# A change to a kernel

A Trainium2 kernel in raw Bass. Each change is traced through the code before it is run; then its result is given, and at the end why.

## The inputs

From the reference program:

~~~python
D_MODEL = 1024
BATCH = 1
SEQ = 512
DEPTH = 2
CHUNK = 64
Q_BLOCK = 128
D_FF = 2816
EPS = 1e-6
ROPE_BASE = 10000.0
ROPE_DIM = 32
MLA_HEADS = 8
MLA_Q_RANK = 256
MLA_KV_RANK = 128
MLA_NOPE = 64
MLA_ROPE = ROPE_DIM
MLA_V = 64
GLA_HEADS = 4
GLA_DK = 32
GLA_DV = 64
GLA_GATE_RANK = 16
GLA_TAU = 16.0
RET_HEADS = 4
RET_DK = ROPE_DIM
RET_DV = 64
MLA_WIDTH = MLA_HEADS * MLA_V
GLA_WIDTH = GLA_HEADS * GLA_DV
RET_WIDTH = RET_HEADS * RET_DV
MIX_WIDTH = MLA_WIDTH + GLA_WIDTH + RET_WIDTH
IN_SPLITS = (
    MLA_Q_RANK, MLA_KV_RANK, MLA_ROPE,
    GLA_HEADS * GLA_DK, GLA_HEADS * GLA_DK, GLA_WIDTH,
    GLA_GATE_RANK, GLA_WIDTH,
    RET_HEADS * RET_DK, RET_HEADS * RET_DK, RET_WIDTH,
    RET_WIDTH,
)
D_IN = sum(IN_SPLITS)
kernel_name = "hybrid_mla_gla_retention_macaron"
_drawn_inputs = setup_inputs
def setup_inputs(seed: int = 0) -> dict:
    key = jax.random.key(seed)
    ks = jax.random.split(key, 24)
    f32 = jnp.float32
    nrm = lambda k, shape, fan_in: jax.random.normal(k, shape, f32) * (fan_in ** -0.5)
    gain = lambda k, n: 1.0 + 0.02 * jax.random.normal(k, (DEPTH, n), f32)
    x = jax.random.normal(ks[0], (BATCH, SEQ, D_MODEL), f32)
    offset = jax.random.randint(ks[1], (BATCH, 1), 0, SEQ, dtype=jnp.int32)
    positions = offset + jnp.arange(SEQ, dtype=jnp.int32)[None, :]
    return {
        "x": x,
        "positions": positions,
        "ffn1_pre_g": gain(ks[2], D_MODEL),
        "ffn1_post_g": gain(ks[3], D_MODEL),
        "ffn1_w_gate": nrm(ks[4], (DEPTH, D_MODEL, D_FF), D_MODEL),
        "ffn1_w_up": nrm(ks[5], (DEPTH, D_MODEL, D_FF), D_MODEL),
        "ffn1_w_down": nrm(ks[6], (DEPTH, D_FF, D_MODEL), D_FF),
        "mix_pre_g": gain(ks[7], D_MODEL),
        "mix_post_g": gain(ks[8], D_MODEL),
        "w_in": nrm(ks[9], (DEPTH, D_MODEL, D_IN), D_MODEL),
        "mla_q_norm_g": gain(ks[10], MLA_Q_RANK),
        "mla_w_q_up": nrm(ks[11], (DEPTH, MLA_Q_RANK, MLA_HEADS * (MLA_NOPE + MLA_ROPE)), MLA_Q_RANK),
        "mla_kv_norm_g": gain(ks[12], MLA_KV_RANK),
        "mla_w_kv_up": nrm(ks[13], (DEPTH, MLA_KV_RANK, MLA_HEADS * (MLA_NOPE + MLA_V)), MLA_KV_RANK),
        "gla_w_gate_up": nrm(ks[14], (DEPTH, GLA_GATE_RANK, GLA_HEADS * GLA_DK), GLA_GATE_RANK),
        "gla_b_gate": 0.1 * jax.random.normal(ks[15], (DEPTH, GLA_HEADS * GLA_DK), f32),
        "gla_norm_g": gain(ks[16], GLA_DV),
        "ret_norm_g": gain(ks[17], RET_DV),
        "w_out": nrm(ks[18], (DEPTH, MIX_WIDTH, D_MODEL), MIX_WIDTH),
        "ffn2_pre_g": gain(ks[19], D_MODEL),
        "ffn2_post_g": gain(ks[20], D_MODEL),
        "ffn2_w_gate": nrm(ks[21], (DEPTH, D_MODEL, D_FF), D_MODEL),
        "ffn2_w_up": nrm(ks[22], (DEPTH, D_MODEL, D_FF), D_MODEL),
        "ffn2_w_down": nrm(ks[23], (DEPTH, D_FF, D_MODEL), D_FF),
    }
def setup_inputs(seed=0):
    import zlib
    import numpy as np
    out = dict(_drawn_inputs(seed))
    spreads = {}
    factors = {'mla_q_norm_g': 8.0,
     'mla_kv_norm_g': 7.035,
     'gla_norm_g': 14.664,
     'ret_norm_g': 15.744,
     'ffn2_pre_g': 3.818,
     'ffn2_post_g': 5.538}
    for name, (base, spread) in spreads.items():
        noise = np.random.default_rng([zlib.crc32(name.encode()), seed]).standard_normal(out[name].shape)
        drawn = base * np.exp(spread * noise) if base else spread * noise
        out[name] = __import__('jax').numpy.asarray(drawn.astype(out[name].dtype))
    for name, factor in factors.items():
        out[name] = (out[name] * factor).astype(out[name].dtype)
    return out
~~~

## The kernel

This version passes the check below. Parts that the changes do not touch are left out, as marked.

~~~python
from contextlib import ExitStack
import concourse.bass as bass
from concourse import mybir
ALU = mybir.AluOpType
ACT = mybir.ActivationFunctionType
F32 = mybir.dt.float32
F32R = mybir.dt.float32r
I32 = mybir.dt.int32
AX_X = mybir.AxisListType.X
P = 128
SEQ = 512
D = 1024
DT = D // P
DEPTH = 2
FF = 2816
FT = FF // P
CHUNK = 64
NCHUNK = SEQ // CHUNK
BLK = SEQ // P
EPS = 1e-6
TAU = 16.0
HEADS = 8
NOPE, ROPE, DV = 64, 32, 64
# ... lines 24 to 26 left out
GV = GH * DV
GATE_RANK = 16
MASKED = -3.0e38
FFN_PAIRS = FT + FT // 2
IN_PAIRS, OUT_PAIRS = 8, 4
# ... lines 32 to 37 stand in the diff
G_Q, G_KV, G_GLA, G_RET = 48, 50, 51, 52
GAINS = 53
C_ID = 0
# ... lines 41 to 44 left out
C_QDEC = C_LOW + CHUNK
C_KDEC = C_QDEC + CHUNK
C_CDEC = C_KDEC + CHUNK
# ... lines 48 to 54 stand in the diff
C2 = 0.0019350051879882812
C3 = TWO_PI - C1 - C2
ROUND = 12582912.0
DVE_STEPS = 158
ACT_STEPS = 2
def hybrid_trunk(nc, x_in, positions, stream, gains_in, w_q_up, w_kv_up, w_gate_up, b_gate, consts, out):
    ctx = ExitStack()
    with ctx:
        def sb(name, shape, dt=F32, stack=ctx):
            return stack.enter_context(nc.sbuf_tensor(name, shape, dt))
        per_layer, ahead = {}, {}
        def sem(name, times, before=0):
            made = ctx.enter_context(nc.semaphore(name))
            per_layer[made], ahead[made] = times, before
            return made
        def counter(layer):
            def due(semaphore, n):
                return layer * per_layer[semaphore] + n + ahead[semaphore]
            return due
        ps = ctx.enter_context(nc.psum_tensor("ps", [P, 8, 512], F32))
        x = sb("x", [P, DT, SEQ])
        xH = sb("xH", [P, DT, SEQ], F32R)
        xL = sb("xL", [P, DT, SEQ], F32R)
        raw = sb("raw", [P, 2, 2 * SLAB])
# ... lines 79 to 86 stand in the diff
        sq = sb("sq", [P, 2, SEQ])
        acc = sb("acc", [P, SEQ])
        ident = sb("ident", [P, P])
        ones = sb("ones", [P, 1])
        ones_row = sb("ones_row", [P, P])
        gains_all = sb("gains_all", [P, DEPTH, GAINS])
        gains = sb("gains", [P, GAINS])
        mean = sb("mean", [P, 32])
# ... lines 95 to 101 left out
        share = sb("share", [P, 2])
        with ExitStack() as hidden:
            hH = sb("hH", [P, FT, SEQ], F32R, hidden)
            hL = sb("hL", [P, FT, SEQ], F32R, hidden)
        mq = sb("mq", [P, 2, SEQ])
        ckv = sb("ckv", [P, SEQ])
        krgg = sb("krgg", [P, SEQ])
        gq = sb("gq", [P, SEQ])
        gk = sb("gk", [P, SEQ])
        rq = sb("rq", [P, SEQ])
# ... lines 112 to 118 stand in the diff
        wkv = sb("wkv", [P, HEADS * (NOPE + DV)])
        wgu = sb("wgu", [P, GH * DK])
        bias = sb("bias", [P, GH * DK])
        const = sb("const", [P, CONSTS])
        zg = sb("zg", [P, SEQ])
        eb = sb("eb", [P, SEQ])
        enb = sb("enb", [P, SEQ])
# ... lines 126 to 151 left out
        landed = [sem(f"pair_landed{i}", 16 * PAIRS // 2) for i in range(2)]
        wH_ready = sem("wH_ready", PAIRS)
# ... lines 154 to 173 stand in the diff
        hH_ready = sem("hH_ready", 2 * FT)
        hL_ready = sem("hL_ready", 2 * FT)
        dve_step = sem("dve_step", DVE_STEPS)
# ... lines 177 to 215 left out
        mixL_ready = sem("mixL_ready", 8)
# ... lines 217 to 230 left out
        turn_kept = sem("turn_kept", HEADS * BLK)
        head_done = sem("head_done", HEADS)
# ... lines 233 to 243 stand in the diff
                    sp.wait_ge(wL_ready, 2 * m + (slot - 1))
                    sp.dma_start(raw[:, slot, :], stream[2 * m + slot]).then_inc(landed[slot], 16)
            for n, k in enumerate(X_ORDER):
                sp.wait_ge(x_ready, ahead[x_ready] + DEPTH * per_layer[x_ready] - DT + n + 1)
                sp.dma_start(out[:, k, :], x[:, k, :]).then_inc(out_stored, 16)
            sp.wait_ge(out_stored, 16 * DT)
        @block.tensor
        def _(pe):
# ... lines 252 to 281 stand in the diff
                    for c in range(BLK):
                        last = mm(ps[:, bank, c * P:(c + 1) * P], rstd[:, c:c + 1].broadcast_to([P, P]), ident[:],
                                  start=True, stop=True)
                    last.then_inc(spread_ready, 1)
                def down_pair(p, slot, moving, first, last_pair):
                    pe.wait_ge(wH_ready, due(wH_ready, p + 1))
                    pe.wait_ge(wL_ready, due(wL_ready, p + 1))
                    for d in F_ORDER:
                        for j in range(2):
                            at = j * SLAB + d * P
                            h, l = moving[j]
                            last = three(ps[:, d, :], WH[:, slot, at:at + P], WL[:, slot, at:at + P], h, l,
                                         first and j == 0, last_pair and j == 1)
                        if last_pair and d != F_ORDER[-1]:
                            last.then_inc(f_ready, 1)
# ... lines 297 to 312 stand in the diff
                        pe.wait_ge(hL_ready, due(hL_ready, FT * f_stage + f + 2))
                        return [(hH[:, f + a, :], hL[:, f + a, :]) for a in range(2)]
                    for j in range(2):
                        down_pair(base + FT + j, (slot + j) % 2, hidden(j, 2 * j), j == 0, False)
                    with pe.Fori(1, FT // 4) as m:
                        for j in range(2):
                            down_pair(base + FT + 2 * m + j, (slot + j) % 2, hidden(j, 4 * m + 2 * j), False, False)
# ... lines 320 to 328 stand in the diff
                    def pair(i, banks, **kw):
                        tiles_pair(base + i, (slot + i) % 2, banks, **kw)
                    def values_pair(i, banks):
                        s = (slot + i) % 2
                        pe.wait_ge(wH_ready, due(wH_ready, base + i + 1))
                        pe.wait_ge(wL_ready, due(wL_ready, base + i + 1))
                        for b in range(BLK):
                            dst = ps[:, banks[b // 2], (b % 2) * GV:(b % 2 + 1) * GV]
                            for k in range(DT):
                                at, tok = k * GV, slice(b * P, (b + 1) * P)
                                mm(dst, xH[:, k, tok], WH[:, s, at:at + GV], start=k == 0, stop=False)
# ... lines 340 to 355 stand in the diff
                        last = mm(dst, ones_row[QK:QK + 1, :], bias[QK:QK + 1, :], start=False, stop=True)
                    last.then_inc(z_ready, 1)
                    values_pair(4, (2, 3))
                    pe.wait_ge(latent_sq, due(latent_sq, 3))
                    for c in range(BLK):
                        tok = slice(c * P, (c + 1) * P)
                        mm(ps[:, 6, c:c + 1], sq[:, 0, tok], ones[:], start=True, stop=False)
                        mm(ps[:, 6, c:c + 1], sq[:, 1, tok], ones[:], start=False, stop=True)
                        last = mm(ps[:, 6, 4 + c:5 + c], acc[:, tok], ones[:], start=True, stop=True)
                    last.then_inc(col_ready, 1)
# ... lines 366 to 374 left out
                    pe.wait_ge(rstd_ready, due(rstd_ready, norm + 2))
# ... lines 376 to 379 left out
                    last.then_inc(spread_ready, 1)
                    pair(7, (2, 3))
                    mm(ps[:, 5, :], rot, rq[:], start=True, stop=True).then_inc(rot_ready, 1)
                    pe.wait_ge(in_kept, due(in_kept, 10))
                    mm(ps[:, 0, :], rot, rk[:], start=True, stop=True).then_inc(rot_ready, 1)
                    mm(ps[0:QK, 1, :], rot[NOPE:QK, 0:QK], krgg[NOPE:QK, :], start=True, stop=True).then_inc(rot_ready, 1)
# ... lines 386 to 396 left out
                    for b in range(BLK):
                        banks = (4, 5) if b % 2 == 0 else (2, 3)
# ... lines 399 to 417 left out
                    def gr_values(b):
                        pe.wait_ge(gr_ready, due(gr_ready, b + 1))
                        for kind, (attn, state) in enumerate(((attn_g, s_gla), (attn_r, s_ret))):
                            for h in range(GH):
                                rows = slice(DV * (h % 2), DV * (h % 2 + 1))
                                bank = 2 * kind + h // 2
# ... lines 424 to 464 left out
                    def make_k(h):
# ... lines 466 to 469 left out
                        at = h * (NOPE + DV)
# ... lines 471 to 477 left out
                    for t in range(4):
                        for c in range(BLK):
                            for h in range(2):
                                at = t * 8 + 2 * c + h
# ... lines 482 to 534 left out
                    pe.wait_ge(mixL_ready, due(mixL_ready, 8))
# ... lines 536 to 544 left out
        def _(act):
            af = nc.scalar.activation
            steps = [0]
            with act.Fori(0, DEPTH) as layer:
                due = counter(layer)
                steps[0] = 0
                def link(instruction):
# ... lines 552 to 558 stand in the diff
                    af(WH[:, slot, :], raw[:, slot, :], ACT.Copy).then_inc(wH_ready, 1)
                def high_at(p):
                    high(p, p // 2, p % 2)
                def split_x(stage, p):
# ... lines 563 to 622 stand in the diff
                    act.dma_start(cos[:].bitcast(I32), positions.partition_broadcast(P)).then_inc(mix_landed, 16)
                    act.dma_start(wq[:, 0, :], w_q_up[layer, 0]).then_inc(mix_landed, 16)
                    act.dma_start(wq[:, 1, :], w_q_up[layer, 1]).then_inc(mix_landed, 16)
                    act.dma_start(wkv[:], w_kv_up[layer]).then_inc(mix_landed, 16)
                    high_at(base + 2)
                    high_at(base + 3)
                    act.wait_ge(angle_ready, due(angle_ready, 1))
                    af(cos[:], sin[:], ACT.Sin, scale=0.5).then_inc(sine_ready, 1)
                    act.wait_ge(sine_ready, due(sine_ready, 1))
                    af(sin[:], sin[:], ACT.Sin).then_inc(sine_ready, 1)
                    act.wait_ge(in_kept, due(in_kept, 3))
                    act.wait_ge(mean_ready, due(mean_ready, norm + 1))
                    for j in range(2):
                        af(sq[:, j, :], mq[:, j, :], ACT.Square).then_inc(latent_sq, 1)
                    af(acc[:], ckv[:], ACT.Square).then_inc(latent_sq, 1)
                    high_at(base + 4)
                    def keep_values(i):
                        banks = (2, 3) if i == 0 else (4, 5)
                        act.wait_ge(pair_done, due(pair_done, base + 5 + i))
                        for b in range(BLK):
                            last = af(v_tok[:, b, i * GV:(i + 1) * GV],
                                      ps[:, banks[b // 2], (b % 2) * GV:(b % 2 + 1) * GV], ACT.Copy,
                                      scale=rx_col[:, b:b + 1])
# ... lines 646 to 651 left out
                    af(kf[:], kf[:], ACT.Ln, bias=1.0).then_inc(soft_ready, 1)
# ... lines 653 to 655 left out
                    af(eb[:], ps[:, 7, :], ACT.Exp).then_inc(exp_ready, 1)
                    af(enb[:], ps[:, 7, :], ACT.Exp, scale=-1.0).then_inc(exp_ready, 1)
# ... lines 658 to 662 left out
                    for t in range(4):
                        act.wait_ge(in_kept, due(in_kept, 9 + t))
                        af(gates[t][:], gates[t][:], ACT.Silu).then_inc(gate_silu, 1)
# ... lines 666 to 668 left out
                    af(kt_gla[:].rearrange("p b f -> p (b f)"), ps[:, 6, :], ACT.Copy).then_inc(kt_kept, 1)
                    act.wait_ge(kt_psum, due(kt_psum, 2))
                    af(kt_ret[:].rearrange("p b f -> p (b f)"), ps[:, 7, :], ACT.Copy).then_inc(kt_kept, 1)
# ... lines 672 to 690 left out
                    def keep_q(h):
# ... lines 692 to 694 left out
                        af(qT[0:QK, h % 2, :], ps[0:QK, 0, :], ACT.Copy).then_inc(q_kept, 1)
                    def keep_k(h):
                        act.wait_ge(k_psum, due(k_psum, h + 1))
                        af(kT[0:NOPE, h % 2, :], ps[0:NOPE, 2, :], ACT.Copy).then_inc(k_kept, 1)
                    keep_q(0)
                    keep_k(0)
                    for t in range(4):
                        act.wait_ge(o_gated, due(o_gated, t + 1))
                        af(xH[:, 4 + t, :], o_tok[t][:], ACT.Copy).then_inc(mixH_ready, 1)
                    def exps(h, b):
                        n = h * BLK + b
                        width = (b + 1) * P
# ... lines 707 to 712 left out
                    def keep_turn(h, b):
# ... lines 714 to 717 left out
                        at = b * (b + 1) // 2 * P
                        af(probT[:, at:at + (b + 1) * P], ps[:, 5 + n % 2, 0:(b + 1) * P],
                           ACT.Copy).then_inc(turn_kept, 1)
                    for h in range(HEADS):
# ... lines 722 to 733 left out
                        if h % 2:
                            act.wait_ge(head_done, due(head_done, h + 1))
# ... lines 736 to 742 stand in the diff
        @block.vector
        def _(dve):
            tt, ts, stt = nc.vector.tensor_tensor, nc.vector.tensor_scalar, nc.vector.scalar_tensor_tensor
            steps = [0]
# ... lines 747 to 754 stand in the diff
                def link(instruction):
                    steps[0] += 1
                    instruction.then_inc(dve_step, 1)
                    dve.wait_ge(dve_step, due(dve_step, steps[0]))
                nc.vector.tensor_copy(gains[:], gains_all[:, bass.ds(layer, 1), :].rearrange("p a g -> p (a g)")).then_inc(gains_ready, 1)
                dve.wait_ge(gains_ready, due(gains_ready, 1))
                def lows(p, slot):
                    dve.wait_ge(wH_ready, due(wH_ready, p + 1))
# ... lines 763 to 779 stand in the diff
                    for j, dst in enumerate((gate, up)):
                        last = tt(dst[:], ps[:, banks[j], :], rstd_x[:], ALU.mult)
                    last.then_inc(gu_scaled, 1)
                    dve.wait_ge(silu_ready, due(silu_ready, n + 1))
# ... lines 784 to 850 stand in the diff
                    dve.wait_ge(mix_landed, due(mix_landed, 16 * 7))
                    link(nc.vector.tensor_copy(sin[:], cos[:].bitcast(I32)))
                    link(ts(sin[:], sin[:], inv_freq, None, ALU.mult))
                    link(ts(cos[:], sin[:], 1.0 / TWO_PI, ROUND, ALU.mult, ALU.add))
                    link(ts(cos[:], cos[:], ROUND, None, ALU.subtract))
                    for c in (C1, C2, C3):
                        link(stt(sin[:], cos[:], -c, sin[:], ALU.mult, ALU.add))
                    ts(sin[:], sin[:], 3.1415925, -3.1415925, ALU.min, ALU.max).then_inc(angle_ready, 1)
                    dve.wait_ge(pair_done, due(pair_done, base + 3))
# ... lines 860 to 864 left out
                    ts(cos[:], cos[:], -2.0, 1.0, ALU.mult, ALU.add).then_inc(rope_ready, 1)
                    dve.wait_ge(pair_done, due(pair_done, base + 4))
# ... lines 867 to 869 left out
                    dve.wait_ge(col_ready, due(col_ready, norm + 2))
                    ts(mean[:, 0:BLK], ps[:, 6, 0:BLK], 1.0 / QR, EPS, ALU.mult, ALU.add)
                    ts(mean[:, BLK:2 * BLK], ps[:, 6, BLK:2 * BLK], 1.0 / KVR, EPS, ALU.mult, ALU.add).then_inc(mean_ready, 1)
                    dve.wait_ge(z_ready, due(z_ready, 1))
                    dve.wait_ge(soft_ready, due(soft_ready, 1))
                    stt(zg[:], ps[:, 7, :], 0.0, kf[:], ALU.min, ALU.subtract).then_inc(log_ready, 1)
# ... lines 876 to 879 left out
                    dve.wait_ge(spread_ready, due(spread_ready, norm + 2))
                    for j in range(2):
                        stt(mq[:, j, :], mq[:, j, :], gains[:, G_Q + j:G_Q + j + 1], ps[:, 6, :], ALU.mult,
                            ALU.mult).then_inc(latent_ready, 1)
                    stt(ckv[:], ckv[:], gains[:, G_KV:G_KV + 1], ps[:, 4, :], ALU.mult, ALU.mult).then_inc(latent_ready, 1)
                    dve.wait_ge(exp_ready, due(exp_ready, 3))
                    tt(kf[:], gk[:], enb[:], ALU.mult).then_inc(k_ready, 1)
                    tt(kb[:], gk[:], eb[:], ALU.mult).then_inc(k_ready, 1)
                    tt(zg[:], zg[:], gk[:], ALU.mult).then_inc(k_ready, 1)
# ... lines 889 to 920 left out
                    for b in range(BLK):
                        banks = (4, 5) if b % 2 == 0 else (2, 3)
                        dve.wait_ge(ds_ready, due(ds_ready, b + 1))
                        for c in range(2 if b < BLK - 1 else 1):
# ... lines 925 to 929 left out
                            else:
                                at = n * CHUNK + CHUNK - 1
# ... lines 932 to 966 left out
                    dve.wait_ge(spread_ready, due(spread_ready, norm + 3))
                    dve.wait_ge(gate_silu, due(gate_silu, 4))
                    dve.wait_ge(o_kept, due(o_kept, 4))
                    for t in range(4):
                        g = G_GLA if t < 2 else G_RET
                        link(stt(o_tok[t][:], o_tok[t][:], gains[:, g:g + 1], ps[:, 4 + t, :], ALU.mult, ALU.mult))
                        tt(o_tok[t][:], o_tok[t][:], gates[t][:], ALU.mult).then_inc(o_gated, 1)
                    for t in range(4):
                        dve.wait_ge(mixH_ready, due(mixH_ready, t + 1))
                        tt(xL[:, 4 + t, :], o_tok[t][:], xH[:, 4 + t, :].bitcast(F32), ALU.subtract).then_inc(mixL_ready, 1)
                    def tops(h, b):
                        n = h * BLK + b
                        width = (b + 1) * P
# ... lines 980 to 983 left out
                        ts(minus_top[:, n % 2:n % 2 + 1], top[:, n % 2:n % 2 + 1], -(QK ** -0.5), None,
                           ALU.mult).then_inc(top_ready, 1)
                    def probs(h, b):
# ... lines 987 to 990 left out
                        ts(pr, pr, share[:, n % 2:n % 2 + 1], None, ALU.mult).then_inc(prob_ready, 1)
                    for h in range(HEADS):
# ... lines 993 to 1002 left out
                        if h % 2:
                            dve.wait_ge(mixH_ready, due(mixH_ready, 4 + h // 2 + 1))
                            tt(xL[:, h // 2, :], ps[:, 7, :], xH[:, h // 2, :].bitcast(F32),
# ... lines 1006 to 1022 stand in the diff
                def power(norm, width):
                    pool.wait_ge(mean_ready, due(mean_ready, norm + 1))
                    nc.gpsimd.tensor_tensor(rstd[:, 0:width], mean[:, 0:width], minus_half[:, 0:width],
                                            ALU.pow).then_inc(rstd_ready, 1)
                split_x(0)
                power(0, 4)
# ... lines 1029 to 1035 stand in the diff
                pool.wait_ge(cleared, due(cleared, 1))
                power(3, 8)
                def queries(b):
# ... lines 1039 to 1054 left out
                pool.sem_inc(pool_passed)
                for j in range(2):
                    if j:
                        pool.wait_ge(kpe_copied, due(kpe_copied, 1))
                        pool.sem_inc(pool_passed)
                    nc.gpsimd.tensor_copy(kT[NOPE:QK, j, :], krgg[NOPE:QK, :]).then_inc(kpe_copied, 1)
                pool.wait_ge(kpe_copied, due(kpe_copied, 2))
                pool.sem_inc(pool_passed)
# ... lines 1063 to 1066 left out
def pack(np, inputs):
# ... lines 1068 to 1072 left out
    for l in range(DEPTH):
# ... lines 1074 to 1081 left out
        at = np.cumsum([0, 256, 128, 32, 128, 128, 256, 16, 256, 128, 128, 256, 256])
        mq, mkv, mkr, gq, gk, gv, gg, gr, rq, rk, rv, rg = (int(a) for a in at[:-1])
# ... lines 1084 to 1142 left out
~~~

## The check

Each version is built for the chip and then run in the instruction-level simulator with its race detector on. The run must end, and the outputs must be finite and agree with the reference within bounds. A version can fail by a data race, a semaphore race, a deadlock, NaN or inf, wrong values, a read of memory that it has not written, or a refusal by the build. The simulator fills memory that was never written with NaN and refuses most reads of bytes that still belong to an earlier tile.

## Change 1, to the kernel above

~~~diff
--- before.py
+++ after.py
@@ -32,6 +32,7 @@
 MIX_PAIRS = IN_PAIRS + OUT_PAIRS
 PAIRS = 2 * FFN_PAIRS + MIX_PAIRS
 SLAB = 8 * P
+SQUARES = 2 * DT - 1
 NORMS = 8
 G_PRE = (0, 16, 32)
 G_POST = (8, 24, 40)
@@ -48,7 +49,7 @@
 C_HSEL = C_CDEC + 1
 C_INV = C_HSEL + 2
 CONSTS = C_INV + 1
-X_ORDER = [1, 0, 2, 3, 4, 5, 6, 7]
+X_ORDER = [0, 1, 2, 3, 4, 5, 6, 7]
 F_ORDER = [4, 5, 6, 7, 0, 1, 2, 3]
 TWO_PI = 6.283185307179586
 C1 = 6.28125
@@ -79,8 +80,8 @@
         WH = sb("WH", [P, 2, 2 * SLAB], F32R)
         WL = sb("WL", [P, 2, 2 * SLAB], F32R)
         rstd_x = sb("rstd_x", [P, SEQ])
-        rstd_f = sb("rstd_f", [P, SEQ])
-        f0 = sb("f0", [P, SEQ])
+        f_last = sb("f_last", [P, SEQ])
+        gate3 = sb("gate3", [P, SEQ])
         gate = sb("gate", [P, SEQ])
         up = sb("up", [P, SEQ])
         xg = [gate, up]
@@ -112,7 +113,7 @@
         rk = sb("rk", [P, SEQ])
         o_tok = [gq, gk, rq, rk]
         v_tok = sb("v_tok", [P, BLK, 2 * GV])
-        gates = [gate, up, f0, rstd_f]
+        gates = [gate, up, f_last, gate3]
         cos = sb("cos", [P, SEQ])
         sin = sb("sin", [P, SEQ])
         wq = sb("wq", [P, 2, HEADS * QK])
@@ -154,20 +155,22 @@
         wL_ready = sem("wL_ready", PAIRS)
         pair_done = sem("pair_done", PAIRS, 2)
         start_landed = sem("start_landed", 0)
+        x_landed = [sem(f"x_landed{i}", 0) for i in range(4)]
         start_ready = sem("start_ready", 0)
         x_ready = sem("x_ready", 3 * DT, DT)
         gains_ready = sem("gains_ready", 1)
         xH_ready = sem("xH_ready", 3 * DT)
-        xL_ready = sem("xL_ready", 3 * DT)
+        xL0_ready = sem("xL0_ready", 3)
+        xL_ready = sem("xL_ready", 3 * (DT - 1))
         sq_ready = sem("sq_ready", 6 * DT)
-        sq_used = sem("sq_used", 6 * DT)
-        f0_ready = sem("f0_ready", 3)
+        sq_used = sem("sq_used", 3 * SQUARES)
+        f_last_kept = sem("f_last_kept", 3)
         f_ready = sem("f_ready", 3 * (DT - 1))
         col_ready = sem("col_ready", NORMS)
         mean_ready = sem("mean_ready", NORMS)
         rstd_ready = sem("rstd_ready", NORMS)
         spread_ready = sem("spread_ready", NORMS)
-        spread_kept = sem("spread_kept", 6)
+        spread_kept = sem("spread_kept", 3)
         gu_scaled = sem("gu_scaled", 2 * FT)
         silu_ready = sem("silu_ready", 2 * FT)
         h_ready = sem("h_ready", 2 * FT)
@@ -233,11 +236,15 @@
         block = ctx.enter_context(nc.Block())
         @block.sync
         def _(sp):
-            sp.dma_start(x[:], x_in).then_inc(start_landed, 16)
+            sp.dma_start(gains_all[:], gains_in.rearrange("l p g -> p l g")).then_inc(start_landed, 16)
+            sp.dma_start(raw[:, 0, :], stream[0]).then_inc(landed[0], 16)
+            for c in range(4):
+                sp.dma_start(x[:, 2 * c:2 * c + 2, :], x_in[:, 2 * c:2 * c + 2, :]).then_inc(x_landed[c], 16)
+            sp.dma_start(raw[:, 1, :], stream[1]).then_inc(landed[1], 16)
             sp.dma_start(ident[:], consts[:, C_ID:C_ID + P]).then_inc(start_landed, 16)
-            sp.dma_start(gains_all[:], gains_in.rearrange("l p g -> p l g")).then_inc(start_landed, 16)
-            for slot in range(2):
-                sp.dma_start(raw[:, slot, :], stream[slot]).then_inc(landed[slot], 16)
+            for c in range(4):
+                sp.wait_ge(x_landed[c], 16)
+                sp.sem_inc(x_ready, 2)
             with sp.Fori(1, DEPTH * PAIRS // 2) as m:
                 for slot in range(2):
                     sp.wait_ge(wH_ready, 2 * m + (slot - 1))
@@ -252,30 +259,47 @@
             mm = nc.tensor.matmul
             pe.sem_inc(pair_done, 2)
             pe.wait_ge(start_ready, 1)
-            pe.wait_ge(start_landed, 48)
+            pe.wait_ge(start_landed, 32)
             def three(dst, wh, wl, xh, xl, start, stop):
                 mm(dst, wh, xh, start=start, stop=False)
                 mm(dst, wh, xl, start=False, stop=False)
                 return mm(dst, wl, xh, start=False, stop=stop)
             with pe.Fori(0, DEPTH) as layer:
                 due = counter(layer)
-                def tiles_pair(p, slot, banks, widths=(P, P), split=None):
+                def first_pair(p, slot, banks, stage):
                     pe.wait_ge(wH_ready, due(wH_ready, p + 1))
                     pe.wait_ge(wL_ready, due(wL_ready, p + 1))
                     for n, k in enumerate(X_ORDER):
-                        if split is not None:
-                            pe.wait_ge(xH_ready, due(xH_ready, split + n + 1))
-                            pe.wait_ge(xL_ready, due(xL_ready, split + n + 1))
+                        pe.wait_ge(xH_ready, due(xH_ready, DT * stage + n + 1))
+                        for j in range(2):
+                            at = j * SLAB + k * P
+                            mm(ps[:, banks[j], :], WH[:, slot, at:at + P], xH[:, k, :], start=n == 0, stop=False)
+                            mm(ps[:, banks[j], :], WL[:, slot, at:at + P], xH[:, k, :], start=False, stop=False)
+                        if n == 0:
+                            pe.wait_ge(xL0_ready, due(xL0_ready, stage + 1))
+                        else:
+                            pe.wait_ge(xL_ready, due(xL_ready, (DT - 1) * stage + n))
+                        for j in range(2):
+                            at = j * SLAB + k * P
+                            last = mm(ps[:, banks[j], :], WH[:, slot, at:at + P], xL[:, k, :],
+                                      start=False, stop=n == DT - 1)
+                    last.then_inc(pair_done, 1)
+                def tiles_pair(p, slot, banks, widths=(P, P), spread_norm=None):
+                    pe.wait_ge(wH_ready, due(wH_ready, p + 1))
+                    pe.wait_ge(wL_ready, due(wL_ready, p + 1))
+                    for n, k in enumerate(X_ORDER):
+                        if n == DT // 2 and spread_norm is not None:
+                            spread(spread_norm, 6)
                         for j in range(2):
                             at = j * SLAB + k * P
                             last = three(ps[0:widths[j], banks[j], :], WH[:, slot, at:at + widths[j]],
                                          WL[:, slot, at:at + widths[j]], xH[:, k, :], xL[:, k, :],
                                          n == 0, n == DT - 1)
                     last.then_inc(pair_done, 1)
-                def columns(src, bank, squares):
+                def columns(bank, squares):
                     pe.wait_ge(sq_used, due(sq_used, squares))
                     for c in range(BLK):
-                        last = mm(ps[:, bank, c:c + 1], src[:, c * P:(c + 1) * P], ones[:], start=True, stop=True)
+                        last = mm(ps[:, bank, c:c + 1], acc[:, c * P:(c + 1) * P], ones[:], start=True, stop=True)
                     last.then_inc(col_ready, 1)
                 def spread(norm, bank):
                     pe.wait_ge(rstd_ready, due(rstd_ready, norm + 1))
@@ -297,16 +321,17 @@
                     last.then_inc(pair_done, 1)
                 def ffn(stage, f_stage, base, norm):
                     slot = base % 2
-                    for i in range(2):
-                        tiles_pair(base + i, (slot + i) % 2, (2 * i, 2 * i + 1),
-                                   split=DT * stage if i == 0 else None)
-                    columns(acc, 4, 2 * DT * stage + DT)
-                    spread(norm, 5)
-                    with pe.Fori(1, FT // 2) as i:
+                    first_pair(base, slot, (0, 7), stage)
+                    tiles_pair(base + 1, 1 - slot, (2, 3))
+                    columns(6, SQUARES * stage + DT)
+                    tiles_pair(base + 2, slot, (4, 5), spread_norm=norm)
+                    with pe.Fori(1, FT // 2 - 1) as i:
                         for j in range(2):
-                            pe.wait_ge(gu_scaled, due(gu_scaled, FT * f_stage + 2 * i + j - 1))
-                            tiles_pair(base + 2 * i + j, (slot + j) % 2, (2 * j, 2 * j + 1))
-                    pe.wait_ge(spread_kept, due(spread_kept, 2 * stage + 1))
+                            pe.wait_ge(gu_scaled, due(gu_scaled, FT * f_stage + 2 * i + j))
+                            tiles_pair(base + 2 * i + 1 + j, (slot + 1 + j) % 2, (2 * j, 2 * j + 1))
+                    pe.wait_ge(gu_scaled, due(gu_scaled, FT * (f_stage + 1) - 2))
+                    tiles_pair(base + FT - 1, 1 - slot, (0, 1))
+                    pe.wait_ge(spread_kept, due(spread_kept, stage + 1))
                     pe.wait_ge(gu_scaled, due(gu_scaled, FT * (f_stage + 1)))
                     def hidden(j, f):
                         pe.wait_ge(hH_ready, due(hH_ready, FT * f_stage + f + 2))
@@ -320,9 +345,17 @@
                     down_pair(base + FT + FT // 2 - 1, slot, hidden(0, FT - 2), False, True)
                     after(stage, norm + 1)
                 def after(stage, norm):
-                    pe.wait_ge(f0_ready, due(f0_ready, stage + 1))
-                    columns(acc, 0, 2 * DT * (stage + 1))
-                    spread(norm, 0)
+                    pe.wait_ge(f_last_kept, due(f_last_kept, stage + 1))
+                    pe.wait_ge(sq_used, due(sq_used, SQUARES * (stage + 1)))
+                    for c in range(BLK):
+                        mm(ps[:, 7, c:c + 1], acc[:, c * P:(c + 1) * P], ones[:], start=c == 0, stop=False,
+                           skip_group_check=True)
+                    pe.wait_ge(sq_ready, due(sq_ready, 2 * DT * (stage + 1)))
+                    for c in range(BLK):
+                        last = mm(ps[:, 7, c:c + 1], sq[:, 1, c * P:(c + 1) * P], ones[:], start=False, stop=True,
+                                  skip_group_check=True)
+                    last.then_inc(col_ready, 1)
+                    spread(norm, 7)
                 def mixer(base, norm):
                     stage = 1
                     slot = base % 2
@@ -340,16 +373,15 @@
                                 mm(dst, xH[:, k, tok], WL[:, s, at:at + GV], start=False, stop=False)
                                 last = mm(dst, xL[:, k, tok], WH[:, s, at:at + GV], start=False, stop=k == DT - 1)
                         last.then_inc(pair_done, 1)
-                    pair(0, (0, 1), split=DT * stage)
+                    first_pair(base, slot, (0, 7), stage)
                     pair(1, (2, 3), widths=(P, QK + GATE_RANK))
-                    columns(acc, 6, 2 * DT * stage + DT)
-                    spread(norm, 7)
-                    pair(2, (4, 5))
+                    columns(6, SQUARES * stage + DT)
+                    pair(2, (4, 5), spread_norm=norm)
                     pe.wait_ge(in_kept, due(in_kept, 2))
                     pair(3, (0, 1))
                     pe.wait_ge(in_kept, due(in_kept, 4))
                     pe.wait_ge(mix_landed, due(mix_landed, 16 * 7))
-                    pe.wait_ge(spread_kept, due(spread_kept, 3))
+                    pe.wait_ge(spread_kept, due(spread_kept, 2))
                     for b in range(BLK):
                         dst = ps[:, 7, b * P:(b + 1) * P]
                         mm(dst, krgg[QK:QK + GATE_RANK, b * P:(b + 1) * P], wgu[QK:QK + GATE_RANK, :], start=True, stop=False)
@@ -552,7 +584,6 @@
                     steps[0] += 1
                     instruction.then_inc(act_step, 1)
                     act.wait_ge(act_step, due(act_step, steps[0]))
-                act.wait_ge(gains_ready, due(gains_ready, 1))
                 def high(p, m, slot):
                     act.wait_ge(landed[slot], due(landed[slot], 16 * (m + 1)))
                     act.wait_ge(pair_done, due(pair_done, p - 1))
@@ -563,60 +594,64 @@
                     for n, k in enumerate(X_ORDER):
                         act.wait_ge(x_ready, due(x_ready, DT * stage + n + 1 - DT))
                         g = gains[:, G_PRE[stage] + k:G_PRE[stage] + k + 1]
-                        af(xH[:, k, :], x[:, k, :], ACT.Copy, scale=g)
-                        if n >= 2:
-                            act.wait_ge(xL_ready, due(xL_ready, DT * stage + n - 1))
-                        af(xg[n % 2][:], x[:, k, :], ACT.Copy, scale=g).then_inc(xH_ready, 1)
+                        last = af(xH[:, k, :], x[:, k, :], ACT.Copy, scale=g)
+                        if n:
+                            if n >= 3:
+                                act.wait_ge(xL_ready, due(xL_ready, (DT - 1) * stage + n - 2))
+                            last = af(xg[n % 2][:], x[:, k, :], ACT.Copy, scale=g)
+                        last.then_inc(xH_ready, 1)
                     high_at(p)
                     for n, k in enumerate(X_ORDER):
-                        square(2 * DT * stage + n, x[:, k, :])
-                def square(n, src):
+                        square(n, SQUARES * stage, x[:, k, :])
+                def square(n, used, src):
                     if n >= 2:
-                        act.wait_ge(sq_used, due(sq_used, n - 1))
+                        act.wait_ge(sq_used, due(sq_used, used + n - 1))
                     af(sq[:, n % 2, :], src, ACT.Square).then_inc(sq_ready, 1)
-                def keep_spread(norm, kept, dst, bank, scale):
+                def keep_spread(stage, norm):
                     act.wait_ge(spread_ready, due(spread_ready, norm + 1))
-                    af(dst[:], ps[:, bank, :], ACT.Copy, scale=scale).then_inc(spread_kept, 1)
+                    af(rstd_x[:], ps[:, 6, :], ACT.Copy).then_inc(spread_kept, 1)
                 def hidden(n, f):
                     act.wait_ge(gu_scaled, due(gu_scaled, n + 1))
                     af(gate[:], gate[:], ACT.Silu).then_inc(silu_ready, 1)
                     act.wait_ge(h_ready, due(h_ready, n + 1))
                     af(hH[:, f, :], up[:], ACT.Copy).then_inc(hH_ready, 1)
-                def after(stage, norm, scale, p):
+                def after(stage, p):
                     for n, d in enumerate(F_ORDER):
                         if n < DT - 1:
                             act.wait_ge(f_ready, due(f_ready, (DT - 1) * stage + n + 1))
                         else:
                             act.wait_ge(pair_done, due(pair_done, p + 1))
-                        square(2 * DT * stage + DT + n, ps[:, d, :])
-                    keep_spread(norm, 0, rstd_f, 0, scale)
+                        square(n, SQUARES * stage + DT, ps[:, d, :])
                 def ffn(stage, f_stage, base, norm):
+                    n0 = FT * f_stage
                     if stage == 0:
                         high_at(base)
+                        act.wait_ge(gains_ready, due(gains_ready, 1))
                     split_x(stage, base + 1)
-                    keep_spread(norm, 0, rstd_x, 5, 1.0)
                     high_at(base + 2)
-                    hidden(FT * f_stage, 0)
-                    slot = (base + 1) % 2
-                    with act.Fori(1, FT // 2) as i:
+                    high_at(base + 3)
+                    keep_spread(stage, norm)
+                    hidden(n0, 0)
+                    hidden(n0 + 1, 1)
+                    high_at(base + 4)
+                    hidden(n0 + 2, 2)
+                    with act.Fori(1, FT // 2 - 1) as i:
                         for j in range(2):
-                            f = 2 * i + j - 1
-                            p = base + 2 + f
-                            high(p, (base + 1 + j) // 2 + i, (base + 1 + j) % 2)
-                            hidden(FT * f_stage + f, f)
+                            f = 2 * i + 1 + j
+                            high(base + 2 + f, (base + 3 + j) // 2 + i, (base + 3 + j) % 2)
+                            hidden(n0 + f, f)
                     high_at(base + FT + 1)
-                    hidden(FT * (f_stage + 1) - 1, FT - 1)
+                    hidden(n0 + FT - 1, FT - 1)
                     with act.Fori(1, FT // 4) as m:
                         for j in range(2):
-                            p = base + FT + 2 * m + j
-                            high(p, (base + FT + j) // 2 + m, (base + FT + j) % 2)
+                            high(base + FT + 2 * m + j, (base + FT + j) // 2 + m, (base + FT + j) % 2)
                     high_at(base + FT + FT // 2 - 1)
                     if stage == 0:
                         high_at(base + FT + FT // 2)
-                    after(stage, norm + 1, 0.5, base + FFN_PAIRS - 1)
+                    after(stage, base + FFN_PAIRS - 1)
                 def mixer(base, norm):
                     split_x(1, base + 1)
-                    keep_spread(norm, 0, rstd_x, 7, 1.0)
+                    keep_spread(1, norm)
                     act.dma_start(const[:], consts).then_inc(mix_landed, 16)
                     act.dma_start(wgu[QK:QK + GATE_RANK, :], w_gate_up[layer]).then_inc(mix_landed, 16)
                     act.dma_start(bias[QK:QK + 1, :], b_gate[layer]).then_inc(mix_landed, 16)
@@ -736,7 +771,7 @@
                             af(xH[:, h // 2, :], ps[:, 7, :], ACT.Copy).then_inc(mixH_ready, 1)
                     for i in range(2, OUT_PAIRS + 1):
                         high_at(base + IN_PAIRS + i)
-                    after(1, norm + 3, 1.0, base + MIX_PAIRS - 1)
+                    after(1, base + MIX_PAIRS - 1)
                 ffn(0, 0, 0, 0)
                 mixer(FFN_PAIRS, 2)
                 ffn(2, 1, FFN_PAIRS + MIX_PAIRS, 6)
@@ -747,8 +782,7 @@
             nc.vector.memset(ones[:], 1.0)
             nc.vector.memset(ones_row[:], 1.0)
             nc.vector.memset(minus_half[:], -0.5).then_inc(start_ready, 1)
-            dve.wait_ge(start_landed, 48)
-            dve.sem_inc(x_ready, DT)
+            dve.wait_ge(start_landed, 32)
             with dve.Fori(0, DEPTH) as layer:
                 due = counter(layer)
                 steps[0] = 0
@@ -763,17 +797,21 @@
                     tt(WL[:, slot, :], raw[:, slot, :], WH[:, slot, :].bitcast(F32), ALU.subtract).then_inc(wL_ready, 1)
                 def low_at(p):
                     lows(p, p % 2)
-                def sum_squares(n0):
-                    for n in range(DT):
-                        dve.wait_ge(sq_ready, due(sq_ready, n0 + n + 1))
-                        if n:
-                            dve.wait_ge(sq_used, due(sq_used, n0 + n))
-                            tt(acc[:], acc[:], sq[:, (n0 + n) % 2, :], ALU.add).then_inc(sq_used, 1)
-                        else:
-                            nc.vector.tensor_copy(acc[:], sq[:, (n0 + n) % 2, :]).then_inc(sq_used, 1)
-                def mean_of(norm, bank, width):
+                def add_square(n, ready, used):
+                    dve.wait_ge(sq_ready, due(sq_ready, ready + n + 1))
+                    if n:
+                        dve.wait_ge(sq_used, due(sq_used, used + n))
+                        tt(acc[:], acc[:], sq[:, n % 2, :], ALU.add).then_inc(sq_used, 1)
+                    else:
+                        nc.vector.tensor_copy(acc[:], sq[:, 0, :]).then_inc(sq_used, 1)
+                def mean_of(norm, bank, scale, eps):
                     dve.wait_ge(col_ready, due(col_ready, norm + 1))
-                    ts(mean[:, 0:BLK], ps[:, bank, 0:BLK], 1.0 / width, EPS, ALU.mult, ALU.add).then_inc(mean_ready, 1)
+                    ts(mean[:, 0:BLK], ps[:, bank, 0:BLK], scale, eps, ALU.mult, ALU.add).then_inc(mean_ready, 1)
+                def low_first(stage):
+                    dve.wait_ge(xH_ready, due(xH_ready, DT * stage + 1))
+                    g = gains[:, G_PRE[stage]:G_PRE[stage] + 1]
+                    stt(xL[:, 0, :], x[:, 0, :], g, xH[:, 0, :].bitcast(F32), ALU.mult,
+                        ALU.subtract).then_inc(xL0_ready, 1)
                 def hidden(n, f, banks, first=False):
                     if not first:
                         dve.wait_ge(hL_ready, due(hL_ready, n))
@@ -784,67 +822,70 @@
                     tt(up[:], gate[:], up[:], ALU.mult).then_inc(h_ready, 1)
                     dve.wait_ge(hH_ready, due(hH_ready, n + 1))
                     tt(hL[:, f, :], up[:], hH[:, f, :].bitcast(F32), ALU.subtract).then_inc(hL_ready, 1)
-                def after(stage, norm, width):
-                    n0 = 2 * DT * stage + DT
-                    for n in range(DT):
-                        dve.wait_ge(sq_ready, due(sq_ready, n0 + n + 1))
-                        if n:
-                            dve.wait_ge(sq_used, due(sq_used, n0 + n))
-                            tt(acc[:], acc[:], sq[:, (n0 + n) % 2, :], ALU.add).then_inc(sq_used, 1)
-                        else:
-                            nc.vector.tensor_copy(acc[:], sq[:, (n0 + n) % 2, :]).then_inc(sq_used, 1)
-                        if F_ORDER[n] == 0:
-                            if stage == 1:
-                                dve.wait_ge(mixL_ready, due(mixL_ready, 8))
-                            nc.vector.tensor_copy(f0[:], ps[:, 0, :]).then_inc(f0_ready, 1)
-                    mean_of(norm, 0, D)
-                    dve.wait_ge(spread_kept, due(spread_kept, 2 * stage + 2))
+                def after(stage, norm, share):
+                    for n in range(DT - 1):
+                        add_square(n, 2 * DT * stage + DT, SQUARES * stage + DT)
+                        if F_ORDER[n] == 7:
+                            nc.vector.tensor_copy(f_last[:], ps[:, 7, :]).then_inc(f_last_kept, 1)
+                    mean_of(norm, 7, 1.0 / (D * share * share), EPS / (share * share))
+                    dve.wait_ge(spread_ready, due(spread_ready, norm + 1))
+                    link(nc.vector.tensor_copy(gate3[:], ps[:, 7, :]))
                     for n, k in enumerate(X_ORDER):
-                        src = f0[:] if k == 0 else ps[:, k, :]
-                        link(tt(acc[:], src, rstd_f[:], ALU.mult))
+                        src = f_last[:] if k == 7 else ps[:, k, :]
+                        link(tt(acc[:], src, gate3[:], ALU.mult))
                         g = G_POST[stage] + k
                         stt(x[:, k, :], acc[:], gains[:, g:g + 1], x[:, k, :], ALU.mult,
                             ALU.add).then_inc(x_ready, 1)
                         dve.wait_ge(x_ready, due(x_ready, DT * stage + n + 1))
+                        if n == 1 and stage < 2:
+                            low_first(stage + 1)
                 def ffn(stage, f_stage, base, norm):
                     n0 = FT * f_stage
                     if stage == 0:
                         low_at(base)
+                        low_first(0)
                     low_at(base + 1)
-                    sum_squares(2 * DT * stage)
-                    mean_of(norm, 4, D)
+                    for n in range(DT):
+                        add_square(n, 2 * DT * stage, SQUARES * stage)
                     low_at(base + 2)
-                    dve.wait_ge(spread_kept, due(spread_kept, 2 * stage + 1))
-                    hidden(n0, 0, (0, 1), first=True)
-                    with dve.Fori(1, FT // 2) as i:
+                    mean_of(norm, 6, 1.0 / D, EPS)
+                    low_at(base + 3)
+                    dve.wait_ge(spread_kept, due(spread_kept, stage + 1))
+                    hidden(n0, 0, (0, 7), first=True)
+                    hidden(n0 + 1, 1, (2, 3))
+                    low_at(base + 4)
+                    dve.wait_ge(pair_done, due(pair_done, base + 3))
+                    hidden(n0 + 2, 2, (4, 5))
+                    with dve.Fori(1, FT // 2 - 1) as i:
                         for j in range(2):
-                            f = 2 * i + j - 1
-                            lows(base + 2 + f, (base + 1 + j) % 2)
+                            f = 2 * i + 1 + j
+                            lows(base + 2 + f, (base + 3 + j) % 2)
                             dve.wait_ge(pair_done, due(pair_done, base + f + 1))
-                            hidden(n0 + f, f, (2, 3) if j == 0 else (0, 1))
+                            hidden(n0 + f, f, (2 * j, 2 * j + 1))
                     low_at(base + FT + 1)
                     dve.wait_ge(pair_done, due(pair_done, base + FT))
-                    hidden(n0 + FT - 1, FT - 1, (2, 3))
+                    hidden(n0 + FT - 1, FT - 1, (0, 1))
                     with dve.Fori(1, FT // 4) as m:
                         for j in range(2):
                             lows(base + FT + 2 * m + j, (base + FT + j) % 2)
                     low_at(base + FT + FT // 2 - 1)
                     if stage == 0:
                         low_at(base + FT + FT // 2)
-                    after(stage, norm + 1, D)
+                    after(stage, norm + 1, 0.5)
                 def mixer(base, norm):
                     low_at(base + 1)
-                    sum_squares(2 * DT)
-                    mean_of(norm, 6, D)
+                    for n in range(DT):
+                        add_square(n, 2 * DT, SQUARES)
                     low_at(base + 2)
+                    mean_of(norm, 6, 1.0 / D, EPS)
                     low_at(base + 3)
                     def keep(bank, dst, r0=0, r1=P):
                         tt(dst[r0:r1], ps[r0:r1, bank, :], rstd_x[r0:r1, :], ALU.mult).then_inc(in_kept, 1)
-                    dve.wait_ge(spread_kept, due(spread_kept, 3))
+                    dve.wait_ge(spread_kept, due(spread_kept, 2))
                     nc.vector.tensor_copy(rx_col[:], rstd[:, 0:BLK])
                     dve.wait_ge(pair_done, due(pair_done, base + 1))
                     keep(0, mq[:, 0, :])
-                    keep(1, mq[:, 1, :])
+                    keep(7, mq[:, 1, :])
                     dve.wait_ge(pair_done, due(pair_done, base + 2))
                     keep(2, ckv)
                     keep(3, krgg, NOPE, QK + GATE_RANK)
@@ -1006,17 +1047,18 @@
                                ALU.subtract).then_inc(mixL_ready, 1)
                     for i in range(OUT_PAIRS + 1):
                         low_at(base + IN_PAIRS + i)
-                    after(1, norm + 3, D)
+                    after(1, norm + 3, 1.0)
                 ffn(0, 0, 0, 0)
                 mixer(FFN_PAIRS, 2)
                 ffn(2, 1, FFN_PAIRS + MIX_PAIRS, 6)
+                print("STEPS", steps)
         @block.gpsimd
         def _(pool):
             pool.wait_ge(start_ready, 1)
             with pool.Fori(0, DEPTH) as layer:
                 due = counter(layer)
                 def split_x(stage):
-                    for n, k in enumerate(X_ORDER):
+                    for n, k in enumerate(X_ORDER[1:], 1):
                         pool.wait_ge(xH_ready, due(xH_ready, DT * stage + n + 1))
                         nc.gpsimd.tensor_tensor(xL[:, k, :], xg[n % 2][:], xH[:, k, :].bitcast(F32),
                                                 ALU.subtract).then_inc(xL_ready, 1)
@@ -1029,7 +1071,7 @@
                 power(1, 4)
                 split_x(1)
                 power(2, 4)
-                pool.wait_ge(spread_kept, due(spread_kept, 3))
+                pool.wait_ge(spread_kept, due(spread_kept, 2))
                 pool.sem_inc(pool_passed)
                 nc.gpsimd.memset(attn_g[:].rearrange("p h i -> p (h i)"), 0.0)
                 nc.gpsimd.memset(qx[:].rearrange("p a b h i -> p (a b h i)"), 0.0).then_inc(cleared, 1)
~~~

### Trace

1. Hunks in order.
 - Constants: `SQUARES = 15`; `X_ORDER` becomes identity.
 - Buffers: `f_last` and `gate3` replace `f0` and `rstd_f`, also in `gates`.
 - Semaphores: `x_landed`, `xL0_ready` and `f_last_kept` are new. `xL_ready` is 21 per layer, `sq_used` 45, `spread_kept` 3.
 - SP: `x` arrives in four chunks, with `sem_inc(x_ready, 2)` each.
 - PE: `first_pair` uses banks 0 and 7; `spread` moves inside `tiles_pair` on bank 6; FFN banks rotate; post-norm sums use bank 7.
 - ACT: `split_x`, `square`, `keep_spread` and the FFN loop are re-indexed.
 - DVE: `add_square`, `low_first`, the FFN loop and `after` are new; a print is added.
 - Pool: `split_x` skips n = 0, and a wait value changes.

2. Start. Are `x` and `gains` present before use? `start_landed` now has two DMAs (gains, ident), giving 32, which PE and DVE wait for. SP waits for each `x_landed[c]` at 16 before adding 2 to `x_ready`. ACT's split waits `DT*0+n+1-DT+8 = n+1`, so tile 0 needs 1 and receives it with chunk 0 in place. ACT waits `gains_ready` before stage 0's split. This closes.

3. Split counts. ACT writes `xg[n % 2]` for n = 1..7 and waits `xL_ready` at n-2 from n = 3. At n = 3 it overwrites `up`, whose n = 1 contents Pool finished at `xL_ready` 1. Pool makes 7 per stage, 21 per layer. DVE makes one `xL0_ready` per stage, 3 per layer. `low_first(stage + 1)` inside `after` at n = 1 waits for ACT's next xH tile 0. ACT needs only the `x_ready` from n = 0, already given, so no cycle forms.

4. Squares. Each stage adds 8 plus 7 on DVE, hence 15; three stages give 45. PE's `columns` waits `15*stage+8`; `after` waits `15*(stage+1)` for acc, then `sq_ready` at `16*(stage+1)` for the eighth square. That square has n = 7 and lies in `sq[:, 1]`, the half PE reads. The latent squares use `latent_sq`, so they do not disturb this count.

5. Bank 7 in `after`. DVE copies bank 7 at n = 3, after the `sq_ready` showing ACT's read has ended. PE waits `f_last_kept` before overwriting it. The first matmul has `start=c == 0`; the Trainium skill's PSUM page says that such a write clears the bits over the bank, so columns 1..3 overwrite and the later `sq` matmuls add. Only one clear occurs in this group. DVE reads the mean before Pool's `rstd_ready`, and PE's spread comes after that. This closes.

6. `first_pair` on banks 0 and 7 while DVE still reads f. DVE reads bank 0 at n = 0, before its first `x_ready`; k = 7 comes from `f_last`; bank 7 was copied to `gate3` before that. PE's xH wait follows that increment. Later banks 2..5 need the whole pair, hence all eight updates. This closes.

7. FFN rotation with FT = 22. Pairs 0, 1, 2 use (0,7), (2,3), (4,5). Trip i = 1, j = 0: pair 3 on (0,1) waits gu 2, after hidden 0. j = 1: pair 4 on (2,3) waits 3, with hidden 1 done. Middle trip i = 5, j = 0: pair 11 on (0,1) waits 10, so hidden 9, f = 2*4+1, has read (0,1). Last trip i = 9: pairs 19 and 20. Pair 21 on (0,1) waits 20, so hidden 19 is done. DVE uses the same banks: f = 3 on (0,1), f = 21 on (0,1).
 ACT highs are base+2, 3, 4, then 5..22, then 23, then 24 on. For f = 3, p = base+5 and m = `(base+3)//2+1`, which equals `(base+5)//2`. No pair is missed.

8. Does the mid-pair spread deadlock? PE in pair base+2 waits `rstd_ready`. The mean needs `columns` (already issued) and DVE's `low_at(base + 2)`; that needs ACT's high for base+2, which waits only for pair base to finish. No link returns to pair base+2's end. Hidden 1 reads banks 2,3 without a `pair_done` wait, but `spread_kept` follows PE's spread, issued after pair base+1; matmuls finish in program order. This closes.

9. The step counter. DVE's `link` does `instruction.then_inc(dve_step, 1)` and `dve.wait_ge(dve_step, due(dve_step, steps[0]))`, where `due` is `layer * per_layer + n`. `per_layer` is `DVE_STEPS = 158`, which stands outside the diff unchanged. Did the number of links change? Old `after`: 8 `link(tt(acc...))` per call, three calls, 24. New `after`: the same 8 plus `link(nc.vector.tensor_copy(gate3[:], ps[:, 7, :]))`, 9 per call, 27. No other link is added or removed by the diff. The links in the left-out lines are unchanged.
 Was 158 exact before? A smaller true count would leave layer 1's first wait at 159 unreachable; a larger one would empty the waits. The passing kernel therefore supports 158, and the new layer makes 161. The added `print("STEPS", steps)` emits this total and alters nothing.

10. Consequence in layer 0: base 0, so waits match increments exactly. At its end `dve_step` holds 161. In layer 1, link n waits 158+n, while the value before that link's own increment is 161+n-1 = 160+n. The wait is met before that increment, so it does not hold for the link's own instruction. This happens on every schedule. It does not stall, because the values are too high rather than too low.

11. What is exposed? In layer 1, the first `after` runs `tensor_copy(gate3, ps bank 7)`, then `tt(acc[:], src, gate3[:], ALU.mult)`. The only wait between them is the link's, for 158+1 = 159 against 161. Next, `stt(x..., acc[:], ...)` reads `acc` just written, with only the link's empty wait. The Trainium skill's VectorE page warns that the DRAIN does not make a same-engine read-after-write safe. Both pairs are therefore unordered accesses in SBUF. The mixer's chain over `sin` and `cos` suffers likewise.
 Is it instead a semaphore race? All `dve_step` increments come from one engine in order, and the early values belong to a finished layer; the direct defect is missing ordering on memory.

12. Remaining places. `mean_of` with scale `1/(D*share²)` and `EPS/share²` makes the reciprocal root carry the factor 0.5, so values agree. `spread_kept` is 1, 2, 3 for the stages, matching PE, DVE and Pool. The mixer reads bank 7 for `mq[:, 1, :]` as `first_pair` wrote it, and PE rewrites bank 7 only after `in_kept` 4.

13. Ranking: the bank, split and square counts close. The one certain fault is the stale `DVE_STEPS`: three extra links per layer empty all link waits in the second layer. The forecast is a data race on VectorE, first at `gate3` in layer 1's first `after`.

Verdict before the run: it fails with a data race (chance of passing: 4 in 100).

### Result

The version deadlocked.

~~~text
DeadlockException: Deadlock detected!
simulate(): machine quiescent with 8 timeline(s) still parked — deadlock:
  Core 0: PE waits for ACT, ACT waits for PE.
  The program has branches, so an instruction said to be still to come may never run.
  Core 0: PE is stuck at I-1059 (EventSemaphore, just before kernel.py:264): wH_ready (Sem102) is 35 and must be >= 36. ACT I-3216 (Activation, kernel.py:590) adds 1 on each pass of its loop, and ACT is stuck in that loop at I-3607; 33 more instructions would add to it.
  Core 0: ACT is stuck at I-3607 (Activation, kernel.py:612): spread_ready (Sem123) is 2 and must be >= 3. PE I-327 (Matmult, kernel.py:307) adds 1 on each pass of its loop, and PE is stuck in that loop at I-1059; 7 more instructions would add to it.
  Core 0: SP is stuck at I-85 (EventSemaphore, just before kernel.py:252): wH_ready (Sem102) is 35 and must be >= 36. ACT I-3216 (Activation, kernel.py:590) adds 1 on each pass of its loop, and ACT is stuck in that loop at I-3607; 33 more instructions would add to it.
  Core 0: DVE is stuck at I-4890 (TensorTensor, kernel.py:797): wH_ready (Sem102) is 35 and must be >= 36. ACT I-3216 (Activation, kernel.py:590) adds 1 on each pass of its loop, and ACT is stuck in that loop at I-3607; 33 more instructions would add to it.
  Core 0: PL is stuck at I-6406 (TensorTensor, kernel.py:1067): mean_ready (Sem121) is 2 and must be >= 3. DVE I-4545 (TensorScalarPtr, kernel.py:809) ad
~~~

## Trying a fix

PE needs `wH_ready` 36, which is layer 0 with `base` 33: the wait for p = 35 at the head of the mixer's `pair(2, (4, 5), spread_norm=norm)`. ACT needs `spread_ready` 3, the wait of `keep_spread(1, norm)` with norm 2. The change put that spread inside pair 35, behind its weight wait, but mixer ACT still runs `keep_spread` before `high_at(base + 2)`. DVE also waits at 36, in `low_at(base + 2)` before `mean_of`; the message is cut in Pool's line. Step 8 checked this only in the FFN order, where the highs come first. A repair that keeps the spread mid-pair must give pair 35's high before ACT waits; moving `high_at(base + 2)` does so and keeps the DMAs' place. Step 9's stale `DVE_STEPS` remains hidden in layer 1: 158 + 3 = 161.

~~~diff
--- before.py
+++ after.py
@@ -57,5 +57,5 @@
 C3 = TWO_PI - C1 - C2
 ROUND = 12582912.0
-DVE_STEPS = 158
+DVE_STEPS = 161
 ACT_STEPS = 2
 def hybrid_trunk(nc, x_in, positions, stream, gains_in, w_q_up, w_kv_up, w_gate_up, b_gate, consts, out):
@@ -652,4 +652,5 @@
                 def mixer(base, norm):
                     split_x(1, base + 1)
+                    high_at(base + 2)
                     keep_spread(1, norm)
                     act.dma_start(const[:], consts).then_inc(mix_landed, 16)
@@ -660,5 +661,4 @@
                     act.dma_start(wq[:, 1, :], w_q_up[layer, 1]).then_inc(mix_landed, 16)
                     act.dma_start(wkv[:], w_kv_up[layer]).then_inc(mix_landed, 16)
-                    high_at(base + 2)
                     high_at(base + 3)
                     act.wait_ge(angle_ready, due(angle_ready, 1))
~~~

The moved high waits only for pair `base`, so DVE's low, the mean and PE's mid-pair spread can follow; `high_at(base + 3)` still comes after it, and DVE needs that only after `mean_of`. With 161, layer 1's link waits count their own increments again. The risk is the total: left-out links are likely unchanged, but a true count below 161 would deadlock layer 1. A fault in the mixer or stage 2, not reached before, could also appear. Chance of passing: 84 in 100.

The patched version passed the check.

The run confirms both edits together; neither was tested alone, and the patched version was not run on a chip. The patch cures the cycle and keeps the whole change, since the mid-pair spread cannot be issued before that high in any case. "The moved high waits only for pair `base`" is false: `high` also waits for `landed[slot]`. The diff leaves the left-out links as they were; the try rests instead on 158 having been the exact total before, which those lines would show and which it took from the passing kernel. `print("STEPS", steps)` may still be removed.

## Why change 1 failed

The rule comes from the code and the message: a blocked wait stops everything behind it on that engine, so the order on two queues can close a cycle.

The previous version issued `spread(norm, 7)` before `pair(2, (4, 5))`, and its DVE ran `mean_of` before `low_at(base + 2)`; together these kept ACT's old order safe.

A chip would hang as well: the Trainium skill's page on debugging hangs names an unsatisfiable set of semaphore waits as a cause. The chip was not run.

The trace in hindsight. Step 8 went wrong. It followed the chain from `rstd_ready` back to ACT's high for base+2, took that high to wait "only for pair base to finish", although `high` also waits for `landed[slot]`, and closed with "No link returns to pair base+2's end". It assumed that ACT reaches that high freely. That holds in `ffn`, where `high_at(base + 2)` and `high_at(base + 3)` precede `keep_spread(stage, norm)`. In `mixer` the failing version put `keep_spread(1, norm)` directly after `split_x(1, base + 1)`, with both highs behind the DMA starts. Step 12 visited the mixer but not this order. Listing ACT's mixer queue beside `pair(2, (4, 5), spread_norm=norm)` would have shown the missing high.

The count of 161 in step 9 agrees with the patched version, which sets `DVE_STEPS = 161` and passes. The stale 158 would have acted only in the second layer; the failing run stopped in the first, so it did not test the race. Step 13's ranking of that count as the one certain fault, and its forecast of a data race as the failure, were false.

To carry over. When a producer such as `spread` is moved inside a block that begins with its own wait, check at every call site that nothing which that wait needs stands, on any engine, behind a wait that itself needs the producer's result.
